# A change to a kernel

A Trainium2 kernel in raw Bass. Each change is traced through the code before it is run; then its result is given, and at the end why.

## The inputs

From the reference program:

~~~python
D_MODEL = 1024
BATCH = 1
SEQ = 512
DEPTH = 1
D_MIX = D_MODEL
N_GROUPS = 4
GROUP = D_MIX // N_GROUPS
HEAD_DIM = 64
LRU_BLOCKS = GROUP // HEAD_DIM
LRU_BLOCK_DIM = GROUP // LRU_BLOCKS
LRU_CONV = 4
LRU_C = 8.0
SC_CONV = 3
FOX_HEADS = GROUP // HEAD_DIM
NSA_HEADS = GROUP // HEAD_DIM
CMP_LEN = 32
CMP_STRIDE = 16
CMP_HIDDEN = 128
SLC_BLOCK = 64
SLC_TOPK = 16
WINDOW = 512
Q_BLOCK = 128
REL_BUCKETS = 32
REL_MAX_DIST = 128
D_FF = ((8 * D_MODEL // 3 + 255) // 256) * 256
NEG_INF = -1e30
BIG = 1e30
RMS_EPS = 1e-6
C_LRU_X = 0
C_LRU_G = C_LRU_X + GROUP
C_SC_B = C_LRU_G + GROUP
C_SC_C = C_SC_B + GROUP
C_SC_X = C_SC_C + GROUP
C_FOX_Q = C_SC_X + GROUP
C_FOX_K = C_FOX_Q + GROUP
C_FOX_V = C_FOX_K + GROUP
C_FOX_F = C_FOX_V + GROUP
C_NSA_Q = C_FOX_F + FOX_HEADS
C_NSA_KV = C_NSA_Q + GROUP
C_NSA_G = C_NSA_KV + 6 * HEAD_DIM
N_IN = C_NSA_G + 3 * NSA_HEADS
DEPTH_2 = 2
GRID_W = 64
CTX_LEN = 256
N_AB_LAYERS = (DEPTH_2 + 1) // 2
N_C_LAYERS = DEPTH_2 // 2
def setup_inputs(seed=0):
    out = dict(first_inputs(seed))
    for name, value in second_inputs(seed + 1).items():
        if name != "x":
            out[name + "_2"] = value
    return out
def setup_inputs(seed=0):
    import zlib
    import numpy as np
    out = dict(_drawn_inputs(seed))
    spreads = {}
    factors = {'lru_b_gates': 5.811,
     'fox_qk_norm': 3.736,
     'nsa_qk_norm': 3.867,
     'nsa_gate_bias': 8.0,
     'norm_ffn': 3.215,
     'norm1_g_2': 3.195,
     'rw_w2_2': 5.145,
     'rw_ln_w_2': 24.126,
     'rw_ln_b_2': 55.111,
     'mla_g_qa_2': 8.0,
     'mla_w_q_up_2': 2.976,
     'mla_g_kva_2': 6.112,
     'mla_g_q_2': 8.0,
     'mla_g_k_2': 8.0,
     'gqa_g_q_2': 8.0,
     'gqa_g_k_2': 8.0,
     'norm2_g_2': 3.938,
     'rw_k_k_2': 4.29,
     'router_b_2': 4.476}
    for name, (base, spread) in spreads.items():
        noise = np.random.default_rng([zlib.crc32(name.encode()), seed]).standard_normal(out[name].shape)
        drawn = base * np.exp(spread * noise) if base else spread * noise
        out[name] = jnp.asarray(drawn.astype(out[name].dtype))
    for name, factor in factors.items():
        out[name] = (out[name] * factor).astype(out[name].dtype)
    return out
~~~

## The kernel

This version passes the check below. Parts that the changes do not touch are left out, as marked.

~~~python
from contextlib import ExitStack, nullcontext
import numpy as np
import concourse.bass as bass
from concourse import mybir
P = 128
F32 = mybir.dt.float32
F32R = mybir.dt.float32r
U32 = mybir.dt.uint32
I32 = mybir.dt.int32
ALU = mybir.AluOpType
ACT = mybir.ActivationFunctionType
AX_X = mybir.AxisListType.X
D = 1024
KT = D // P
# ... lines 15 to 51 left out
        self.kern = k
# ... lines 53 to 67 left out
    def tensor(self, pe):
        pass
# ... lines 70 to 86 left out
    def n(self):
        return len(self.order)
    def take(self, n):
        first = self.n
        self.order += range(self.at, self.at + n)
        self.at += n
        return first
    def hold(self):
        first = self.n
        self.order += [None] * SLOTS
        return first
    def take_listed(self, entries, skip):
        first = self.n
        self.order += entries
        self.at += skip
        return first
def segments(tokens):
# ... lines 104 to 109 stand in the diff
        self.gain, self.ones, self.shift, self.parts = gain, ones, shift, parts
        self.first, self.end = segs[0][0], segs[-1][1]
        self.W = W = 256 if len(segs) == 2 else P
        self.blocks = [(a, a + W) for a in range(self.first, self.end, W)]
        self.runs = [(a, b, (a - self.first) // W, (b - a) // W) for a, b in segs]
        self.width = tiles // group * W
        self.squares = [self.count(f"norm_squares_{x}", n) for x, n in
                        (("act", tiles - len(self.by_vector)), ("dve", len(self.by_vector)))]
        self.sums, self.roots = self.count("norm_sums", 1), self.count("norm_roots", 1)
        self.inverses, self.spread = self.count("norm_inverses", 1), self.count("norm_spread", 1)
        self.scaled = self.count("norm_scaled", tiles)
        self.ready = self.count("norm_shifted", tiles) if shift is not None else self.scaled
        if parts is not None:
            self.rounded = self.count("operand_rounded", tiles)
    @property
    def by_vector(self):
        return [t for t in range(self.tiles) if t % 3 == 2]
    def sum_bank(self, j, g, n=1):
        return self.kern.ps[0][32 * j:32 * j + 32, g * self.W:(g + n) * self.W]
    def root(self, lo, hi):
        return self.kern.rstd[lo:hi, 0, 0:self.width]
    def tensor(self, pe):
        t_, ident = self.nc.tensor, self.kern.ident
        for t in range(self.tiles):
            s, base = self.squares[t in self.by_vector]
            pe.wait_ge(s, base + (self.by_vector.index(t) if t in self.by_vector else t - t // 3) + 1)
            for j, (a, b) in enumerate(self.blocks):
# ... lines 137 to 148 stand in the diff
            if t not in self.by_vector:
                s_.activation(self.dst[:, t, toks], self.src[:, t, toks], ACT.Square).then_inc(self.squares[0][0], 1)
        act.wait_ge(self.sums[0], self.sums[1] + 1)
        n = 32 * len(self.blocks)
        s_.activation(self.root(0, n), self.kern.ps[0][0:n, 0:self.width], ACT.Sqrt,
                      bias=self.kern.eps[0:n, 0:1]).then_inc(self.roots[0], 1)
        for t in range(self.tiles):
            if self.shift is not None:
                act.wait_ge(self.scaled[0], self.scaled[1] + t + 1)
                for a, b, _, _ in self.runs:
                    last = s_.activation(self.dst[:, t, a:b], self.dst[:, t, a:b], ACT.Identity, bias=self.shift(t, a))
                act.drain().then_inc(self.ready[0], 1)
            elif self.parts is not None:
                act.wait_ge(self.scaled[0], self.scaled[1] + t + 1)
            if self.parts is not None:
                s_.activation(self.parts[0][:, t, :], self.dst[:, t, toks], ACT.Copy).then_inc(self.rounded[0], 1)
    def rest(self, eng, me, t):
# ... lines 166 to 176 left out
        dve.wait_ge(self.spread[0], self.spread[1] + 1)
        for t in range(self.tiles):
            g = t // self.group
            for a, b, j, n in self.runs:
                shape = lambda x: x.rearrange("p (n w) -> p n w", n=n)
                v.scalar_tensor_tensor(out=shape(self.dst[:, t, a:b]), in0=shape(self.src[:, t, a:b]), scalar=self.gain(t, a),
                                       in1=self.kern.psum[:, 4 + j:4 + j + n, g * W:(g + 1) * W], op0=ALU.mult, op1=ALU.mult)
            dve.drain().then_inc(self.scaled[0], 1)
        if self.parts is not None:
            for t in range(self.REST_BY_POOL, self.tiles):
                self.rest(v, dve, t)
    def gpsimd(self, pool):
        if self.parts is not None:
            for t in range(self.REST_BY_POOL):
                self.rest(self.nc.gpsimd, pool, t)
class Split(Stage):
    def __init__(self, k, src, hi, lo, tiles=KT):
# ... lines 194 to 199 stand in the diff
    def vector(self, dve):
        for t in range(self.tiles):
            dve.wait_ge(self.rounded[0], self.rounded[1] + t + 1)
            self.nc.vector.tensor_tensor(out=self.lo[:, t, :], in0=self.src[:, t, :], in1=self.hi[:, t, :].bitcast(F32),
                                         op=ALU.subtract)
class Project(Stage):
    def __init__(self, k, src, segs, tiles, out, at, gate=None, heads=False):
        super().__init__(k)
        self.src, self.segs, self.tiles, self.out, self.gate, self.heads = src, segs, tiles, out, gate, heads
        self.items = -(-tiles // 2)
        self.first = k.ring.take(self.items)
        self.w_hi = k.part_r(at, 2, KT, P)
        k.tally.claim("weights_used", self.items)
        self.groups = [(t, s) for t in range(tiles) for s in segs]
        self.rounded, self.split = self.count("tile_rounded", tiles), self.count("tile_split", tiles)
        self.summed = self.count("tile_summed", len(self.groups))
        self.moved = [self.count(f"tile_moved_{e}", (len(self.groups) + 1 - e) // 2) for e in (0, 1)]
# ... lines 217 to 222 left out
    def tensor(self, pe):
        hi, lo = self.src
        for n, (t, (a, b)) in enumerate(self.groups):
            if n % len(self.segs) == 0:
                pe.wait_ge(self.split[0], self.split[1] + t + 1)
            if n >= 8:
                s, base = self.moved[n % 2]
                pe.wait_ge(s, base + (n - 8) // 2 + 1)
            w_hi, w_lo = self.w_hi[:, t % 2], self.tile_weights(self.kern.slots_r, t)
            passes = [(w, x, kt) for kt in range(KT) for w, x in ((w_hi, hi), (w_hi, lo), (w_lo, hi))]
            for i, (w, x, kt) in enumerate(passes):
                last = self.nc.tensor.matmul(self.bank(n), w[:, kt, :], x[:, kt, a:b], start=(i == 0),
                                             stop=(i == len(passes) - 1))
            last.then_inc(self.summed[0], 1)
            if n % len(self.segs) == len(self.segs) - 1 and (t % 2 or t == self.tiles - 1):
                pe.drain().then_inc(self.tally.sem("weights_used"), 1)
# ... lines 239 to 292 left out
    def tensor(self, pe):
        n = 0
        for i, cols in enumerate(self.cols):
            w = self.kern.slot_ready(pe, self.first + i).rearrange("p (k c) -> p k c", k=KT)
            for t in self.token_tiles:
                if n >= 4:
                    pe.wait_ge(self.moved[0], self.moved[1] + n - 3)
                for kt in range(KT):
                    last = self.nc.tensor.matmul(self.bank(n), self.src[:, kt, t * P:(t + 1) * P], w[:, kt, 0:cols],
                                                 start=(kt == 0), stop=(kt == KT - 1))
                last.then_inc(self.summed[0], 1)
                n += 1
            pe.drain().then_inc(self.tally.sem("weights_used"), 1)
# ... lines 306 to 337 left out
    def tensor(self, pe):
        nc, kern, ns = self.nc, self.kern, self.ns
        def body(i, chunks):
            units = [(c, s) for c in range(chunks) for s in range(ns)]
            def weights(item, **shape):
                pe.wait_ge(self.split[0], i * 6 + (self.split[1] + item - self.first + 1))
                return [w.rearrange("p (k c) -> p k c", **shape) for w in
                        (kern.w_hi[:, item % 3, :], kern.slots_r[:, item % SLOTS, :])]
            def products(bank, w, x, n):
                for k in range(n):
                    for j, (p, q) in enumerate(((0, 0), (0, 1), (1, 0))):
                        last = nc.tensor.matmul(bank, w(p, k), x(q, k), start=(k == j == 0), stop=(k == n - 1 and j == 2))
                return last
            def gate_up(v):
                c, s = units[v]
                a, b = self.segs[s]
                u = i * (2 * ns) + v
                for which in (0, 1):
                    w = weights(self.item(chunks, c, which), k=KT)
                    for ft in (0, 1):
                        if which == 0:
                            pe.wait_ge(self.raw[0], u * 2 + (self.raw[1] + ft - 1))
                        last = products(self.gu_bank(which, ft)[:, 0:b - a], lambda p, k: w[p][:, k, ft * P:(ft + 1) * P],
                                        lambda q, k: self.src[q][:, k, a:b], KT)
                        if which:
                            last.then_inc(self.gu[0], 1)
                if s == ns - 1:
                    pe.drain().then_inc(self.tally.sem("weights_used"), 2)
            def down(v):
                c, s = units[v]
                a, b = self.segs[s]
                u = i * (2 * ns) + v
                w = weights(self.item(chunks, c, 2), k=2)
                pe.wait_ge(self.hid[0], u * 2 + (self.hid[1] + 2))
                for n in range(KT):
                    pe.wait_ge(self.added[0], u * 8 + (self.added[1] + n - (1 if n < 2 else 2)))
                    products(kern.ps[5 + n % 3][:, 0:b - a], lambda p, k: w[p][:, k, n * P:(n + 1) * P],
                             lambda q, k: kern.hidden[q][:, v % 2, k, 0:b - a], 2).then_inc(self.down[0], 1)
                if s == ns - 1:
                    pe.drain().then_inc(self.tally.sem("weights_used"), 1)
            gate_up(0)
            for v in range(1, len(units)):
                gate_up(v)
                down(v - 1)
            down(len(units) - 1)
        self.turns(pe, body)
    def scalar(self, act):
        nc, kern, ns = self.nc, self.kern, self.ns
# ... lines 386 to 414 left out
        nc, kern, ns = self.nc, self.kern, self.ns
# ... lines 416 to 490 left out
class HeadNorm(Stage):
    def __init__(self, k, units, d, work, eps=None):
# ... lines 493 to 495 left out
        widths = sorted({x.shape[-1] for x, _ in units})
# ... lines 497 to 517 left out
        x = self.units[n][2]
        return self.squares[0:self.d, n % 4, 0:x.shape[-1]]
    def bank(self, n):
        return self.kern.ps[2 + n % 6]
    def scalar(self, act):
        nc, kern = self.nc, self.kern
        nc.scalar.activation(self.ident_r, kern.ident, ACT.Copy).then_inc(self.hot[0], 1)
        for g, w in enumerate(self.widths):
            for n, (ug, j, x, _) in enumerate(self.units):
                if ug == g and n % 2 == 0:
                    if n >= 4:
                        act.wait_ge(self.sum[0], self.sum[1] + n - 3)
                    nc.scalar.activation(self.square_of(n), x, ACT.Square).then_inc(self.sq[0][0], 1)
            act.wait_ge(self.sum[0], self.sum[1] + self.ends(g))
            nc.scalar.activation(self.root_of(g), kern.ps[g][:, 0:w], ACT.Sqrt, bias=self.eps[:, 0:1],
                                 scale=1.0 / self.d).then_inc(self.root[0], 1)
        for g, w in enumerate(self.widths):
            act.wait_ge(self.inv[0], self.inv[1] + g + 1)
# ... lines 536 to 541 stand in the diff
            w, last = self.widths[g], len(self.groups[g]) - 1
# ... lines 543 to 548 stand in the diff
            if j == 0:
                pe.wait_ge(self.lo[0], self.lo[1] + g + 1)
            if n >= 6:
                pe.wait_ge(self.done[0], self.done[1] + n - 5)
            w, r = self.widths[g], self.row(j)
            hot = self.ident_r[:, r:r + 1].broadcast_to([P, P])
            for part in (0, 1):
# ... lines 556 to 561 stand in the diff
            if n % 2:
                if n >= 4:
                    dve.wait_ge(self.sum[0], self.sum[1] + n - 3)
                v.tensor_tensor(out=self.square_of(n), in0=x, in1=x, op=ALU.mult).then_inc(self.sq[1][0], 1)
        for g, w in enumerate(self.widths):
            dve.wait_ge(self.root[0], self.root[1] + g + 1)
            v.reciprocal(self.root_of(g), self.root_of(g)).then_inc(self.inv[0], 1)
            dve.drain()
            dve.wait_ge(self.hi[0], self.hi[1] + g + 1)
            v.tensor_tensor(out=self.parts[:, g, 1, 0:w], in0=self.root_of(g), in1=self.parts[:, g, 0, 0:w].bitcast(F32),
                            op=ALU.subtract).then_inc(self.lo[0], 1)
        for n, (g, j, x, gain) in enumerate(self.units):
            dve.wait_ge(self.spread[0], self.spread[1] + n + 1)
            v.scalar_tensor_tensor(out=x, in0=x, scalar=gain, in1=self.bank(n)[0:d, 0:self.widths[g]], op0=ALU.mult,
                                   op1=ALU.mult).then_inc(self.done[0], 1)
class HeadNormOne(Stage):
    def __init__(self, k, units, ones, d, eps=None):
        super().__init__(k)
# ... lines 580 to 587 left out
        nc, kern, d = self.nc, self.kern, self.d
# ... lines 589 to 602 left out
    def tensor(self, pe):
        kern, d = self.kern, self.d
        for n, (x, _) in enumerate(self.units):
            w = x.shape[-1]
            pe.wait_ge(self.sq[0], self.sq[1] + n + 1)
            if n >= 4:
                pe.wait_ge(self.root[0], self.root[1] + n - 3)
            self.nc.tensor.matmul(kern.ps[n % 4][0:d, 0:w], self.ones, kern.scratch[0:d, n % 2, 0:w],
                                  start=True, stop=True).then_inc(self.sum[0], 1)
    def vector(self, dve):
        kern, d = self.kern, self.d
        for n, (x, gain) in enumerate(self.units):
            r = kern.scratch[0:d, 2 + n % 2, 0:x.shape[-1]]
            dve.wait_ge(self.root[0], self.root[1] + n + 1)
            self.nc.vector.reciprocal(r, r)
            dve.drain()
            self.nc.vector.scalar_tensor_tensor(out=x, in0=x, scalar=gain, in1=r, op0=ALU.mult,
                                                op1=ALU.mult).then_inc(self.done[0], 1)
class Rope(Stage):
    def __init__(self, k, units, rot_t, cos, sin, d):
        super().__init__(k)
        self.units, self.rot_t, self.cos, self.sin, self.d = units, rot_t, cos, sin, d
        self.rot = self.count("rope_rotated", len(units))
        self.scaled = self.count("rope_scaled", len(units))
        self.done = self.count("rope_done", len(units))
# ... lines 628 to 638 stand in the diff
                pool.wait_ge(self.done[0], self.done[1] + n - 3)
            self.nc.gpsimd.tensor_tensor(out=self.straight(n), in0=x, in1=self.cos, op=ALU.mult).then_inc(self.scaled[0], 1)
    def vector(self, dve):
        v, d = self.nc.vector, self.d
        def rotated(n):
            dve.wait_ge(self.rot[0], self.rot[1] + n + 1)
            t = self.kern.ps[n % 4][0:d, :]
            v.tensor_tensor(out=t, in0=t, in1=self.sin, op=ALU.mult)
            dve.drain()
        rotated(0)
        for n, x in enumerate(self.units):
            if n + 1 < len(self.units):
                rotated(n + 1)
            dve.wait_ge(self.scaled[0], self.scaled[1] + n + 1)
            v.tensor_tensor(out=x, in0=self.straight(n), in1=self.kern.ps[n % 4][0:d, :], op=ALU.add).then_inc(self.done[0], 1)
class Attention(Stage):
    def __init__(self, k, d, keys, kv_heads, per_kv, q_tiles, q, key, value, out, bias=None, factor=None, add=False, ada=None, ada_at=0):
# ... lines 656 to 672 left out
    def tensor(self, pe):
        nc, kern = self.nc, self.kern
        pt = kern.psum[:, 4:6, :].rearrange("p a b -> p (a b)")
        def scores(hk, u, par):
            pe.wait_ge(self.staged[0], u + (self.staged[1] + 1))
            s = self.s_psum(par)
            for a in range(0, self.keys, 512):
                b = min(a + 512, self.keys)
                last = nc.tensor.matmul(s[:, a:b], kern.q_stage[0:self.d, par, :], self.key(hk, a, b),
                                        start=True, stop=True)
            last.then_inc(self.scores[0], 1)
        def turn(hk, ahead):
            for v, (h, t, u, par) in enumerate(self.units(hk)):
                pe.wait_ge(self.exped[0], u + (self.exped[1] + 1))
                pe.wait_ge(self.copied[0], u + self.copied[1])
                for i, n in self.kts:
                    last = nc.tensor.transpose(pt[0:n, i * P:i * P + P], self.probs[:, par, i * P:i * P + n],
                                               kern.ident)
                last.then_inc(self.turned[0], 1)
                if ahead or v + 2 < self.per:
                    scores(hk + (v + 2) // self.per, u + 2, par)
                if self.ada is not None:
                    self.ada.products(pe, self.ada_at + u)
                    if self.ada_at + u:
                        self.ada.turn(pe, self.ada_at + u - 1)
                    if self.ada_at + u == self.ada.n - 1:
                        self.ada.turn(pe, self.ada_at + u)
                pe.wait_ge(self.copied[0], u + (self.copied[1] + 1))
                pe.wait_ge(self.outed[0], u + (self.outed[1] - 1))
                for i, n in self.kts:
                    last = nc.tensor.matmul(kern.ps[6 + par][:, 0:HD], self.probs_t[0:n, par, i * P:(i + 1) * P],
                                            self.value(i, n, hk), start=(i == 0), stop=(i == len(self.kts) - 1))
                last.then_inc(self.pv[0], 1)
        scores(0, 0, 0)
        scores(0, 1, 1)
        if self.ada is not None:
            for hk in range(self.hk):
                turn(hk, hk < self.hk - 1)
            return
        with pe.Fori(0, self.hk - 1) as hk:
            turn(hk, True)
        turn(self.hk - 1, False)
# ... lines 715 to 720 left out
        nc, kern = self.nc, self.kern
# ... lines 722 to 750 left out
        nc, kern = self.nc, self.kern
# ... lines 752 to 796 left out
class PairAttention(Stage):
# ... lines 798 to 814 left out
    def score_bank(self, u):
        groups, keys, _ = self.units[u]
# ... lines 817 to 824 left out
    def tensor(self, pe):
        t_, kern, U = self.nc.tensor, self.kern, len(self.units)
        def scores(u):
            pe.wait_ge(self.staged[0], self.staged[1] + self.needs(u))
            groups, keys, _ = self.units[u]
# ... lines 830 to 835 left out
        def turn(u):
# ... lines 837 to 841 left out
            for i in self.key_tiles(u):
                last = t_.transpose(self.turned_bank(u)[:, i * P:(i + 1) * P], self.probs[:, u % 2, i * P:(i + 1) * P], kern.ident)
# ... lines 844 to 863 left out
        t_.transpose(kern.ps[0][0:U, 0:P], self.sums, kern.ident).then_inc(self.inv_turned[0], 1)
        pe.wait_ge(self.inv_moved[0], self.inv_moved[1] + 1)
        pe.wait_ge(self.outed[0], self.outed[1] + U // 2)
        for g, (pairs, _) in enumerate(self.groups):
            for i, p in enumerate(pairs):
                for e in (0, 1):
                    hot = kern.ident[0:U, 2 * p + e:2 * p + e + 1].broadcast_to([U, 64])
# ... lines 871 to 876 left out
    def scalar(self, act):
        s_, U = self.nc.scalar, len(self.units)
        def exponentials(u):
# ... lines 880 to 882 left out
            groups, keys, _ = self.units[u]
# ... lines 884 to 899 left out
        v, kern, U = self.nc.vector, self.kern, len(self.units)
# ... lines 901 to 922 left out
class Turn(Stage):
# ... lines 924 to 928 left out
    def tensor(self, pe):
        for n, (blocks, _) in enumerate(self.groups):
            if n >= 4:
                pe.wait_ge(self.moved[0], self.moved[1] + n - 3)
            for i, x in enumerate(blocks):
                last = self.nc.tensor.transpose(self.kern.ps[n % 4][:, i * P:(i + 1) * P], x, self.kern.ident)
            last.then_inc(self.turned[0], 1)
# ... lines 936 to 1006 left out
    def tensor(self, pe):
        pe.wait_ge(self.v[0], self.v[1] + 1)
        for n in range(4):
            last = self.nc.tensor.matmul(self.kern.ps[n][:, :], self.kern.const("lru_wg", n * P, P),
                                         self.xc[:, n % 2, :], start=True, stop=True)
        last.then_inc(self.p[0], 1)
# ... lines 1013 to 1033 left out
class FoxRows(Stage):
# ... lines 1035 to 1038 left out
    def tensor(self, pe):
        for t in range(SEQ // P):
            last = self.nc.tensor.transpose(self.kern.ps[0][0:4, t * P:(t + 1) * P], self.toks[:, t, 396:400],
                                            self.kern.ident)
        last.then_inc(self.turned[0], 1)
    def scalar(self, act):
        act.wait_ge(self.turned[0], self.turned[1] + 1)
        self.nc.scalar.activation(self.rows, self.kern.ps[0][0:4, :], ACT.Copy)
class Scale(Stage):
    def __init__(self, k, items):
        super().__init__(k)
        self.items = items
    def vector(self, dve):
        for dst, src, factor in self.items:
            self.nc.vector.tensor_scalar(dst, src, factor, None, ALU.mult)
class FoxGates(Stage):
    def __init__(self, k, f, q_rows, k_rows, work):
        super().__init__(k)
        self.f, self.q_rows, self.k_rows = f, q_rows, k_rows
        self.x, self.e, self.c = (work[0:4, n * SEQ:(n + 1) * SEQ] for n in range(3))
        self.one = work[0:4, 3 * SEQ:4 * SEQ]
# ... lines 1060 to 1065 stand in the diff
        v.tensor_scalar(self.f, self.f, self.kern.const("fox_fb", 0)[0:4, :], None, ALU.add)
        dve.drain()
        v.tensor_scalar(self.x, self.f, -1.0, None, ALU.mult)
        dve.drain()
        v.tensor_tensor(out=self.x, in0=self.x, in1=self.f, op=ALU.max)
        v.tensor_scalar(self.f, self.f, 0.0, None, ALU.min)
        dve.drain().then_inc(self.v[0], 1)
        dve.wait_ge(self.a[0], self.a[1] + 1)
        v.tensor_tensor(out=self.f, in0=self.f, in1=self.e, op=ALU.subtract)
        dve.drain()
        v.tensor_tensor_scan(self.c, self.one, self.f, 0.0, ALU.mult, ALU.add)
        dve.drain()
        v.tensor_scalar(self.x, self.c, -1.0, None, ALU.mult)
        dve.drain().then_inc(self.v[0], 1)
    def scalar(self, act):
        s = self.nc.scalar
        act.wait_ge(self.v[0], self.v[1] + 1)
        s.activation(self.e, self.x, ACT.Exp, scale=-1.0)
# ... lines 1084 to 1092 left out
class Compress(Stage):
    def __init__(self, k, xk, xv, w1, w2, pos, kc, vc, work):
        super().__init__(k)
        self.x, self.w1, self.w2, self.pos, self.kc, self.vc = (xk, xv), w1, w2, pos, kc, vc
        n = CMP_LEN * 32
        self.blocks = [work[j * HD:(j + 1) * HD, 0:n].rearrange("p (l n) -> p l n", n=32) for j in (0, 1)]
        self.hid = [work[:, n + j * 32:n + (j + 1) * 32] for j in (0, 1)]
        self.v = self.count("compress_blocks", 2)
        self.p = self.count("compress_summed", 4)
        self.a = self.count("compress_hidden", 2)
    def vector(self, dve):
        v = self.nc.vector
        for j in (0, 1):
            for l in range(CMP_LEN):
                x = self.x[j][:, l:l + CMP_STRIDE * (N_CMP - 1) + 1:CMP_STRIDE]
                last = v.tensor_scalar(self.blocks[j][:, l, 0:N_CMP], x, self.pos[:, j * CMP_LEN + l:j * CMP_LEN + l + 1],
                                       None, ALU.add)
            last.then_inc(self.v[0], 1)
        dve.wait_ge(self.p[0], self.p[1] + 4)
        v.tensor_copy(self.kc, self.kern.ps[2][0:HD, 0:N_CMP])
# ... lines 1113 to 1123 stand in the diff
                 stop=True).then_inc(self.p[0], 1)
        pe.wait_ge(self.a[0], self.a[1] + 2)
        t.matmul(self.kern.ps[3][0:N_CMP, 0:HD], self.hid[1][:, 0:N_CMP], self.w2[:, 1, :], start=True,
                 stop=True).then_inc(self.p[0], 1)
    def scalar(self, act):
        for j in (0, 1):
            act.wait_ge(self.p[0], self.p[1] + j + 1)
            self.nc.scalar.activation(self.hid[j][:, 0:N_CMP], self.kern.ps[j][:, 0:N_CMP],
                                      ACT.Gelu_apprx_tanh).then_inc(self.a[0], 1)
class NsaGates(Stage):
    def __init__(self, k, gates):
        super().__init__(k)
        self.gates = gates
        self.v = self.count("nsa_biased", 1)
        self.a = self.count("nsa_gates", 1)
    def vector(self, dve):
        for t in range(SEQ // P):
            last = self.nc.vector.tensor_tensor(out=self.gates[:, t, :], in0=self.gates[:, t, :],
# ... lines 1142 to 1151 left out
        self.kern, self.nc, self.tally = k, k.nc, k.tally
# ... lines 1153 to 1220 left out
class LocalProject(Stage):
# ... lines 1222 to 1229 left out
    def tensor(self, pe):
        for n, (pairs, _) in enumerate(self.groups):
            if n >= 8:
                s, base = self.moved[n % 2]
                pe.wait_ge(s, base + (n - 8) // 2 + 1)
            for i, (w, x) in enumerate(pairs):
                last = self.nc.tensor.matmul(self.bank(n), w, x, start=(i == 0), stop=(i == len(pairs) - 1))
            last.then_inc(self.summed[0], 1)
# ... lines 1238 to 1253 left out
        self.p, self.tiles, self.mu, self.tmp, self.tanh, self.sigm = p, tiles, mu, tmp, tanh, sigm
# ... lines 1255 to 1272 left out
class WkvPrep(Stage):
# ... lines 1274 to 1279 left out
        self.sigmoids = self.count("wkv_sigmoids", n)
        self.squares = self.count("norm_squares_act", 4)
        self.sums = self.count("norm_sums", 1)
        self.roots = self.count("norm_roots", 1)
        self.inverses = self.count("norm_inverses", 1)
        self.spread = self.count("head_spread", 8)
        self.normed = self.count("head_normed", 8)
        self.first = k.ring.hold()
        k.tally.claim("weights_used", SLOTS)
    SEGS = ((0, CTX), (CTX, ALLTOK))
    def bank(self, i):
        a, b = self.SEGS[self.items[i][3]]
        return self.kern.ps[i % 4][:, 0:b - a]
    def sum_bank(self, s):
        a, b = self.SEGS[s]
        return self.kern.ps[4 + s][0:32, 0:b - a]
    def spread_bank(self, i):
        a, b = self.SEGS[i % 2]
# ... lines 1298 to 1303 stand in the diff
                last = t.matmul(self.sum_bank(s), w.head_rows[:, c * 32:(c + 1) * 32], w.sq[:, c, a:b], start=(c == 0),
                                stop=(c == 3))
        last.then_inc(self.sums[0], 1)
        for i, (kind, c, d, s) in enumerate(self.items):
            if i >= 4:
                pe.wait_ge(self.sigmoids[0], self.sigmoids[1] + i - 3)
            a, b = self.SEGS[s]
            lora, x = ((w.w2, w.w1), (w.a2, w.a1))[kind]
            t.matmul(self.bank(i), lora[64 * d:64 * d + 64, c * P:(c + 1) * P], x[64 * d:64 * d + 64, a:b], start=True,
                     stop=True).then_inc(self.logits[0], 1)
            if i == 7:
# ... lines 1315 to 1320 stand in the diff
        a, b = self.SEGS[j % 2]
        self.nc.tensor.matmul(self.spread_bank(j), self.w.head_spread[0:32, j // 2 * P:(j // 2 + 1) * P],
                              self.w.root[0:32, a:b], start=True, stop=True).then_inc(self.spread[0], 1)
    def scalar(self, act):
        s_, w = self.nc.scalar, self.w
        for c in range(4):
            s_.activation(w.sq[:, c, :], w.k[:, c, :], ACT.Square, scale=w.csts[:, c * 8 + 4:c * 8 + 5]).then_inc(
                self.squares[0], 1)
        act.wait_ge(self.sums[0], self.sums[1] + 1)
        for s, (a, b) in enumerate(self.SEGS):
            last = s_.activation(w.root[0:32, a:b], self.sum_bank(s), ACT.Sqrt, bias=w.tiny[0:32, :])
        last.then_inc(self.roots[0], 1)
        for slot in range(SLOTS):
            self.kern.slot_ready(act, self.first + slot)
        for i, (kind, c, d, s) in enumerate(self.items):
            act.wait_ge(self.logits[0], self.logits[1] + i + 1)
            a, b = self.SEGS[s]
# ... lines 1338 to 1367 left out
class Wkv(Stage):
# ... lines 1369 to 1418 left out
    def tensor(self, pe):
        t, w, psum = self.nc.tensor, self.w, self.kern.psum
        ident = self.kern.ident
        corners = ((0, 0), (1, 1), (0, 1), (1, 0))
        def step(n):
# ... lines 1424 to 1442 left out
            for bank, x in ((7, w.vc), (4, w.bt), (5, w.kt)):
                for c in range(4):
                    last = t.transpose(psum[:, bank, c * P:(c + 1) * P], x[:, c * P:(c + 1) * P], ident)
# ... lines 1446 to 1533 left out
        s, w, psum = self.nc.scalar, self.w, self.kern.psum
# ... lines 1535 to 1686 left out
class RwkvOut(Stage):
# ... lines 1688 to 1694 left out
        self.sums = self.count("norm_sums", n)
        self.squares = self.count("norm_squares_dve", n)
        self.variances = self.count("variance_sums", n)
        self.roots = self.count("norm_roots", n)
    def parts(self, n):
        c, (a, b) = self.units[n]
        return c, b - a, [x[:, c, a:b] for x in (self.y, self.ks, self.r, self.v_, self.g)] + [self.tmp[:, n % 2, 0:b - a]]
    def bank(self, n, i):
        return self.kern.ps[n % 2 * 3 + i][:, 0:self.parts(n)[1]]
    def tensor(self, pe):
        t = self.nc.tensor
        def variance(n):
            pe.wait_ge(self.squares[0], self.squares[1] + n + 1)
            t.matmul(self.bank(n, 2), self.mean_ones, self.parts(n)[2][5], start=True,
                     stop=True).then_inc(self.variances[0], 1)
        for n in range(len(self.units)):
            _, _, (y, ks, r, v, g, tmp) = self.parts(n)
# ... lines 1712 to 1719 stand in the diff
            act.wait_ge(self.variances[0], self.variances[1] + n + 1)
            self.nc.scalar.activation(self.parts(n)[2][5], self.bank(n, 2), ACT.Sqrt,
                                      bias=self.eps).then_inc(self.roots[0], 1)
    def vector(self, dve):
        e = self.nc.vector
        def keys(n):
            c, _, (y, ks, r, v, g, tmp) = self.parts(n)
            e.scalar_tensor_tensor(out=ks, in0=ks, scalar=self.vecs[:, 8 + c:9 + c], in1=r, op0=ALU.mult, op1=ALU.mult)
            dve.drain().then_inc(self.keys[0], 1)
        def centre(n):
            c, _, (y, ks, r, v, g, tmp) = self.parts(n)
            dve.wait_ge(self.sums[0], self.sums[1] + n + 1)
            e.tensor_tensor(out=y, in0=y, in1=self.bank(n, 0), op=ALU.subtract)
            e.tensor_tensor(out=ks, in0=v, in1=self.bank(n, 1), op=ALU.mult)
            dve.drain()
            e.tensor_tensor(out=tmp, in0=y, in1=y, op=ALU.mult)
            dve.drain().then_inc(self.squares[0], 1)
        def finish(n):
            c, _, (y, ks, r, v, g, tmp) = self.parts(n)
# ... lines 1739 to 1761 left out
class MoeViews:
    CONSTS = (("upper", P), ("ones", P), ("lanes", P), ("before4", 16), ("before16", 256), ("thresholds", 5), ("jump0", 16),
              ("first_slot", 16), ("tile_slot", 27), ("overflow_no", 11), ("token_6", 12), ("token_4", 8))
    def __init__(self, k, n):
        self.n, self.over = n, 2 * n - 1
        self.tiles = N_EXP + self.over
# ... lines 1768 to 1772 left out
        width = sum(c for _, c in self.CONSTS)
        self.consts = k.part(20608, width)
        at, view = 0, {}
        for name, cols in self.CONSTS:
            view[name] = self.consts[:, at:at + cols]
# ... lines 1778 to 1786 left out
class MoeFront(Stage):
    def __init__(self, k, h, parts, dst, segs, gate, tiles, rw, rb, m):
        super().__init__(k)
        self.h, self.tiles, self.rw, self.rb, self.m = h, tiles, rw, rb, m
# ... lines 1791 to 1829 left out
        self.q, self.pos, self.both = take(e), take(e), take(2 * e)
# ... lines 1831 to 1842 left out
    def tensor(self, pe):
        t, kern, n, m, W = self.nc.tensor, self.kern, self.n, self.m, self.W
# ... lines 1845 to 1852 left out
        def token_scores():
            pe.wait_ge(self.copied[0], self.copied[1] + 1)
            for i in range(n):
                last = t.transpose(kern.ps[5][:, i * N_EXP:(i + 1) * N_EXP], self.turned_scores[:, i * P:(i + 1) * P],
                                   kern.ident[0:N_EXP, 0:N_EXP])
            last.then_inc(self.turned[0], 1)
        def row_tile(i):
# ... lines 1860 to 1862 left out
            for kt in range(KT):
                last = t.transpose(self.row_banks(i)[kt // 4][:, kt % 4 * P:(kt % 4 + 1) * P],
                                   self.h[:, kt, tile * P:(tile + 1) * P], kern.ident)
# ... lines 1866 to 1936 left out
        s_, kern, n, W = self.nc.scalar, self.kern, self.n, self.W
# ... lines 1938 to 1975 left out
        v, n, m, ps = self.nc.vector, self.n, self.m, self.kern.ps
# ... lines 1977 to 2050 left out
        before = self.gt[:, 0:256].rearrange("p (a b) -> p a b", a=N_EXP)
# ... lines 2052 to 2112 left out
class SparseExperts(Stage):
# ... lines 2114 to 2148 left out
    def tensor(self, pe):
        nc, kern, T = self.nc, self.kern, self.T
        ps = kern.ps
        def tokens(t):
# ... lines 2153 to 2157 left out
            for kt in range(KT):
                last = nc.tensor.transpose(ps[2 + kt // 4][:, kt % 4 * P:(kt % 4 + 1) * P],
                                           self.tok[:, t % 3, kt * P:(kt + 1) * P], kern.ident)
# ... lines 2161 to 2174 left out
        def hidden(t):
# ... lines 2176 to 2178 left out
            for j in (0, 1):
                last = nc.tensor.transpose(ps[4][:, j * P:(j + 1) * P], self.h[:, t % 2, j * P:(j + 1) * P], kern.ident)
# ... lines 2181 to 2202 left out
        nc, ps, T = self.nc, self.kern.ps, self.T
# ... lines 2204 to 2234 left out
        nc, ps, T = self.nc, self.kern.ps, self.T
# ... lines 2236 to 2287 left out
class Combine(Stage):
    def __init__(self, k, m, tiles, dst, gate):
        super().__init__(k)
        self.m, self.tiles, self.dst, self.gate, self.n = m, tiles, dst, gate, len(tiles)
# ... lines 2292 to 2331 left out
    def tensor(self, pe):
        for u in range(self.n // 2):
            if u >= 2:
                pe.wait_ge(self.added[0], self.added[1] + u - 1)
            for half in (0, 1):
                i = 2 * u + half
                pe.wait_ge(self.joined[0], self.joined[1] + i + 1)
                for kt in range(KT):
                    last = self.nc.tensor.transpose(self.bank(u, kt)[:, half * P:(half + 1) * P],
                                                    self.rows[:, 0, i, kt * P:(kt + 1) * P], self.kern.ident)
            last.then_inc(self.turned[0], 1)
ARENA = 24000
class Kernel:
    def __init__(self, nc, ctx, A):
# ... lines 2346 to 2352 left out
        self.psum = ctx.enter_context(nc.psum_tensor("psum", [P, 8, 512], F32))
        self.ps = [self.psum[:, i, :] for i in range(8)]
# ... lines 2355 to 2359 left out
        self.x_t = sb("x_t", [P, KT, ALLTOK])
        self.h_t, self.h_r = sb_twice("h_t", [P, KT, ALLTOK])
        self.consts = sb("consts", [P, A["consts"].shape[1]])
        self.arena, self.arena_r = sb_twice("arena", [P, ARENA])
        self.rstd = sb("rstd", [P, 4, 512])
        self.scratch = self.rstd
        self.small = sb("small", [P, 24])
        self.mod_all = sb("mod_all", [P, 256])
        self.h_flat = self.h_t[:, :, :].rearrange("p a b -> p (a b)")
        self.stat = sb("stat", [P, 16])
        self.row_max, self.neg_max = self.stat[:, 0:2], self.stat[:, 2:4]
        self.row_sum, self.row_inv = self.stat[:, 4:6], self.stat[:, 6:8]
        self.q_stage = sb("q_stage", [P, 2, P])
        self.ada_rows = self.h_t[:, 0:2, 0:256]
        self.c_pad = self.h_t[:, 2, 0:256].rearrange("p (k c) -> p k c", k=KT)
        self.cond, self.cond_sig = self.h_t[:, 3, 0:16], self.h_t[:, 3, 16:32]
        c = self.const
        self.ident, self.eps, self.one = c("ident", 0, P), c("eps", 0), c("one", 0)
# ... lines 2378 to 2383 stand in the diff
        pe.wait_ge(self.tally.sem(f"slot_{item % SLOTS}_loaded"), turn * 16 + 16 * (item // SLOTS + 1))
        return self.slot(item)
    def part_r(self, at, *dims):
        return self.part(at, *dims, arena=self.arena_r)
    def part(self, at, *dims, parts=P, arena=None):
        n = int(np.prod(dims))
        assert at + n <= ARENA, (at, dims)
        v = (self.arena if arena is None else arena)[0:parts, at:at + n]
        if len(dims) == 1:
            return v
        names = "abc"[:len(dims)]
        return v.rearrange(f"p ({' '.join(names)}) -> p {' '.join(names)}", **{x: d for x, d in zip(names[1:], dims[1:])})
    def attention_buffers(self, at, keys):
        self.biased = self.part(at, 2, keys)
        self.probs = self.part(at + 2 * keys, 2, keys)
        self.probs_t = self.part(at + 4 * keys, 2, max(keys, P))
        return at + 4 * keys + 2 * max(keys, P)
    def block_one(self):
# ... lines 2402 to 2405 left out
        FromHbm(self, [(self.consts[:, :], A["consts"]), (x[:, :, lat], A["x"]), (self.cond, A["c"])])
# ... lines 2407 to 2482 left out
    def block_two(self):
# ... lines 2484 to 2548 left out
        w.strict, w.incl, w.first_low, w.first_up, w.eye = (const(CHUNK) for _ in range(5))
# ... lines 2550 to 2558 left out
        w.en, w.bt, w.kt, w.vc, w.kd, w.s = (take(512) for _ in range(6))
        rows_at = at[0]
        w.br, w.kr, w.vr = (take(512) for _ in range(3))
# ... lines 2562 to 2615 left out
    def moe(self, segs, gain, shift, gate, layer):
# ... lines 2617 to 2621 left out
        tiles = list(range(segs[0][0] // P, ALLTOK // P))
# ... lines 2623 to 2625 left out
        self.stages[-1].beside([(m.consts, self.A["moe_consts"])])
# ... lines 2627 to 2635 left out
def build(nc, A, out):
    with ExitStack() as ctx:
# ... lines 2638 to 2649 left out
        def _(sp):
# ... lines 2651 to 2674 left out
        def _(pe):
# ... lines 2676 to 2680 left out
        def _(act):
# ... lines 2682 to 2686 left out
        def _(dve):
# ... lines 2688 to 2692 left out
        def _(pool):
# ... lines 2694 to 2701 left out
def fmaj(v, tiles=None):
# ... lines 2703 to 2756 left out
def host_block_one(i):
# ... lines 2758 to 2776 left out
    consts = [
        ("ident", np.eye(P)), ("eps", np.full((P, 1), EPS)), ("one", np.ones((P, 1))),
# ... lines 2779 to 2810 left out
    return items, consts, extra
# ... lines 2812 to 2830 left out
def host_block_two(i):
# ... lines 2832 to 2854 left out
    consts = [
# ... lines 2856 to 2894 left out
    return items, consts, extra
def kernel(**inputs):
# ... lines 2897 to 2900 left out
    arrays = {"weights": np.concatenate(items1 + items2), "consts": pack_consts(consts1 + consts2), **extra1, **extra2}
# ... lines 2902 to 2914 left out
~~~

## The check

Each version is built for the chip and then run in the instruction-level simulator with its race detector on. The run must end, and the outputs must be finite and agree with the reference within bounds. A version can fail by a data race, a semaphore race, a deadlock, NaN or inf, wrong values, a read of memory that it has not written, or a refusal by the build. The simulator fills memory that was never written with NaN and refuses most reads of bytes that still belong to an earlier tile. The race detector takes semaphore waits and drains, with what follows from them, as order. Queue order serves between TensorE's matmuls and transposes, except in the row-tile case below; on another engine it does not order a compute instruction's write after an earlier compute instruction's read, whatever the distance. It also counts as data races, when nothing orders them, two engines on one PSUM bank and 32-partition quadrant, reads included; two matmuls from different row tiles of one tiling mode into one bank and quadrant; and two Pool instructions in which different Q7 cores both read or both write the same 16 partitions, the cores being counted from each operand's start partition. A wait on an engine's compute instruction covers its earlier compute instructions. Most reads of SBUF or PSUM bytes last written under another tensor's name are refused, padding included.

## Change 1, to the kernel above

~~~diff
--- before.py
+++ after.py
@@ -104,6 +104,7 @@
     return [(0, CTX), (CTX, ALLTOK)] if tokens == ALLTOK else [(CTX, ALLTOK)]
 class Norm(Stage):
     REST_BY_POOL = 5
+    WARM_ROOT, WARM_END = 8, 20
     def __init__(self, k, src, dst, tiles, group, segs, gain, ones, shift=None, parts=None):
         super().__init__(k)
         self.src, self.dst, self.tiles, self.group = src, dst, tiles, group
@@ -137,12 +138,14 @@
                 last = t_.matmul(self.sum_bank(j, t // self.group), self.ones[:, 0:32], self.dst[:, t, a:b],
                                  start=(t % self.group == 0), stop=(t % self.group == self.group - 1))
         pe.drain().then_inc(self.sums[0], 1)
+        self.kern.warm(self.kern.ps[7], self.WARM_ROOT)
         pe.wait_ge(self.inverses[0], self.inverses[1] + 1)
         for j in range(len(self.blocks)):
             rows = slice(32 * j, 32 * j + 32)
             t_.matmul(self.kern.ps[4 + j][:, 0:self.width], ident[rows, 32 * j:32 * j + 1].broadcast_to([32, P]),
                       self.root(32 * j, 32 * j + 32), start=True, stop=True)
         pe.drain().then_inc(self.spread[0], 1)
+        self.kern.warm(self.kern.ps[7], self.WARM_END if self.tiles == KT else 0)
     def scalar(self, act):
         s_, toks = self.nc.scalar, slice(self.first, self.end)
         for t in range(self.tiles):
@@ -194,6 +197,8 @@
         super().__init__(k)
         self.src, self.hi, self.lo, self.tiles = src, hi, lo, tiles
         self.rounded = self.count("operand_rounded", tiles)
+    def tensor(self, pe):
+        self.kern.warm(self.kern.ps[7], 16)
     def scalar(self, act):
         for t in range(self.tiles):
             self.nc.scalar.activation(self.hi[:, t, :], self.src[:, t, :], ACT.Copy).then_inc(self.rounded[0], 1)
@@ -536,6 +541,7 @@
             nc.scalar.activation(self.parts[:, g, 0, 0:w], self.root_of(g), ACT.Copy).then_inc(self.hi[0], 1)
     def tensor(self, pe):
         kern, d = self.kern, self.d
+        kern.warm(kern.ps[7], 4)
         for n, (g, j, x, _) in enumerate(self.units):
             s, base = self.sq[n % 2]
             pe.wait_ge(s, base + n // 2 + 1)
@@ -543,6 +549,8 @@
             r, at = j // 4, 32 * (j % 4)
             self.nc.tensor.matmul(kern.ps[g][at:at + 32, 0:w], kern.const("one_of_63", 31 - r, 32)[0:d, :],
                                   self.square_of(n), start=(r == 0), stop=(j + 4 > last)).then_inc(self.sum[0], 1)
+            kern.warm(kern.ps[7], 1)
+        kern.warm(kern.ps[7], 16)
         for n, (g, j, x, _) in enumerate(self.units):
             if n == 0:
                 pe.wait_ge(self.hot[0], self.hot[1] + 1)
@@ -556,6 +564,7 @@
                 last = self.nc.tensor.matmul(self.bank(n)[:, 0:w], hot, self.parts[:, g, part, 0:w], start=(part == 0),
                                              stop=(part == 1))
             last.then_inc(self.spread[0], 1)
+        kern.warm(kern.ps[0], 12)
     def vector(self, dve):
         v, kern, d = self.nc.vector, self.kern, self.d
         for n, (g, j, x, _) in enumerate(self.units):
@@ -628,11 +637,13 @@
     def straight(self, n):
         return self.kern.scratch[0:self.d, n % 4, :]
     def tensor(self, pe):
+        self.kern.warm(self.kern.ps[7], 4)
         for n, x in enumerate(self.units):
             if n >= 4:
                 pe.wait_ge(self.done[0], self.done[1] + n - 3)
             self.nc.tensor.matmul(self.kern.ps[n % 4][0:self.d, :], self.rot_t, x, start=True,
                                   stop=True).then_inc(self.rot[0], 1)
+            self.kern.warm(self.kern.ps[7], 1)
     def gpsimd(self, pool):
         for n, x in enumerate(self.units):
             if n >= 4:
@@ -1060,6 +1071,8 @@
         self.v = self.count("fox_vector", 2)
         self.a = self.count("fox_scalar", 1)
         self.stored = self.count("fox_rows_stored", 64)
+    def tensor(self, pe):
+        self.kern.warm(self.kern.ps[7], 20)
     def vector(self, dve):
         v = self.nc.vector
         v.memset(self.one, 1.0)
@@ -1113,11 +1126,14 @@
         v.tensor_copy(self.vc, self.kern.ps[3][0:N_CMP, 0:HD])
     def tensor(self, pe):
         t = self.nc.tensor
+        self.kern.warm(self.kern.ps[7], 16)
         for j in (0, 1):
             pe.wait_ge(self.v[0], self.v[1] + j + 1)
             for l in range(CMP_LEN):
                 last = t.matmul(self.kern.ps[j][:, 0:N_CMP], self.w1[j][:, l, :], self.blocks[j][:, l, 0:N_CMP],
                                 start=(l == 0), stop=(l == CMP_LEN - 1))
+                if l % 8 == 7:
+                    self.kern.warm(self.kern.ps[7], 2)
             last.then_inc(self.p[0], 1)
         pe.wait_ge(self.a[0], self.a[1] + 1)
         t.matmul(self.kern.ps[2][0:HD, 0:N_CMP], self.w2[:, 0, :], self.hid[0][:, 0:N_CMP], start=True,
@@ -1298,6 +1314,7 @@
         return self.kern.ps[6 + i % 2][:, 0:b - a]
     def tensor(self, pe):
         t, w = self.nc.tensor, self.w
+        self.kern.warm(self.kern.ps[7], 8)
         for c in range(4):
             pe.wait_ge(self.squares[0], self.squares[1] + c + 1)
             for s, (a, b) in enumerate(self.SEGS):
@@ -1315,6 +1332,7 @@
                 pe.wait_ge(self.inverses[0], self.inverses[1] + 1)
             if 7 <= i <= 28 and i % 3 == 1:
                 self.spread_one(pe, i // 3 - 2)
+            self.kern.warm(self.kern.ps[7 if i < 7 else 5], 1)
     def spread_one(self, pe, j):
         if j >= 2:
             pe.wait_ge(self.normed[0], self.normed[1] + j - 1)
@@ -1712,8 +1730,10 @@
             pe.wait_ge(self.keys[0], self.keys[1] + n + 1)
             t.matmul(self.bank(n, 0), self.mean_ones, y, start=True, stop=True)
             t.matmul(self.bank(n, 1), self.sum_ones, ks, start=True, stop=True).then_inc(self.sums[0], 1)
+            self.kern.warm(self.kern.ps[7], 4)
             if n:
                 variance(n - 1)
+                self.kern.warm(self.kern.ps[7], 4)
         variance(len(self.units) - 1)
     def scalar(self, act):
         for n in range(len(self.units)):
@@ -2378,6 +2398,9 @@
     def const(self, name, at, n=1):
         off = CONST_AT[name]
         return self.consts[:, off + at:off + at + n]
+    def warm(self, bank, n):
+        for _ in range(n):
+            self.nc.tensor.matmul(bank[:, 0:P], self.ident, self.consts[:, 0:P], start=True, stop=True)
     def slot(self, item):
         return self.slots[:, item % SLOTS, :]
     def slot_ready(self, pe, item, turn=0):
~~~

### Trace

1. Hunks in order.
- Norm gains `WARM_ROOT, WARM_END = 8, 20`.
- Norm.tensor adds 8 dummy matmuls into `ps[7]` after the sums drain, and 20 more (if `tiles == KT`) after the spread drain.
- Split gains a `tensor` with 16 into `ps[7]`.
- HeadNorm.tensor adds 4 at the start, 1 per unit and 16 after the sums into `ps[7]`, then 12 into `ps[0]` at the end.
- Rope adds 4, then 1 per unit, into `ps[7]`.
- FoxGates gains 20 into `ps[7]`.
- Compress adds 16, then 2 per eight `l`, into `ps[7]`.
- WkvPrep adds 8 into `ps[7]`, then one per item into `ps[7]` (i < 7) or `ps[5]`.
- RwkvOut adds 4 and 4 into `ps[7]`.
- Kernel gains `warm`. No semaphore is added anywhere.

2. The helper. `matmul(bank[:, 0:P], self.ident, self.consts[:, 0:P], start=True, stop=True)` takes F32 [128,128] operands from SBUF and writes an F32 PSUM output of 128 columns, 512 bytes, inside one 2 KiB bank. That is legal for TensorE. It writes all four quadrants, columns 0 to 127. With `start=True` it clears the written-bits of the whole bank, as the Trainium skill's PSUM page says, so a group open in that bank would be spoiled. It waits on nothing and signals nothing. Each call site must therefore have its bank free on the other engines.

3. Norm, geometry. `self.W = W = 256 if len(segs) == 2 else P`. The function `segments` returns `[(0, CTX), (CTX, ALLTOK)]` or only `[(CTX, ALLTOK)]`. CTX is 256, and the latent segment has 512 tokens, so ALLTOK is 768.
- Two segments: W = 256, blocks start at 0, 256 and 512, giving j = 0, 1, 2.
- One segment: W = 128, blocks start at 256, 384, 512 and 640, giving j = 0 to 3.

The sums go to `ps[0]`, rows 32j. The spread goes to `self.kern.ps[4 + j][:, 0:self.width]`, so banks 4, 5, 6 with two segments and banks 4, 5, 6, 7 with one.

4. Norm, first warm (8 into `ps[7]`). Is bank 7 in use within the stage at that point? The sums are in `ps[0]`, and the spread to `ps[7]` comes later on the same queue. TensorE order places the warm writes before the spread matmul, whose `start=True` overwrites them. The row-tile clause concerns two row tiles of one tiling mode; a full 128-row matmul followed by a 32-row one is not that. Within the stage this place is clear.

5. Norm, second warm (20 into `ps[7]`). Is bank 7 being read by VectorE then? The sequence on PE is: spread matmul j = 3 writes `ps[7][:, 0:128]`; `pe.drain().then_inc(self.spread[0], 1)`; then twenty matmuls on `ps[7][:, 0:128]` at once. VectorE does `dve.wait_ge(self.spread[0], self.spread[1] + 1)` and then, for each t, reads `in1=self.kern.psum[:, 4 + j:4 + j + n, g * W:(g + 1) * W]`.

For one segment `self.runs` holds (256, 768, 0, 4), since (768-256)//128 = 4, so the read is `psum[:, 4:8, 0:128]` when g = 0. That includes bank 7, columns 0 to 127: exactly the bytes that warm overwrites.

With tiles = 8, trips t = 0, t = 4 and t = 7 read the same four banks whenever t // group is 0. Nothing on PE waits for `scaled` before the warm matmuls. The spread increment orders the reads after the spread, and the warm matmuls after the spread too, but leaves warm and reads unordered with each other. It is a PE write against a DVE read of one bank and quadrant.

6. Does a one-segment Norm with `tiles == KT` exist? The constructor call in `block_one` is left out. The printed lines point to it: the code has a distinct W = P arm, the first `FromHbm` of `block_one` loads only `x[:, :, lat]` of x, SEQ is 512, and `moe` takes `segs` whose first start may be non-zero, with constants for both 6 and 4 token tiles (`token_6`, `token_4`). D = 1024 gives KT = 8 tiles of model width. A latent-only norm over the model width is what `block_one` needs. The finding stands on that.

For values, bank 7 would afterwards hold ident.T @ consts[:, 0:128] instead of the reciprocal root for tokens 640 to 767, so wrong numbers are also possible; the unordered access is met first.

7. HeadNorm. Sums are in `ps[g]`, spread in `ps[2 + n % 6]`, banks 2 to 7. The `ps[7]` warms precede the spread of n = 5, which is the first to touch bank 7, on the same queue. The one after each sum matmul is in bank 7, not in an open sum group, provided g is not 7; `bank(n)` starts at 2, so g is 0 or 1. The final warm uses `ps[0]`: ACT reads `kern.ps[g]` for the root, and PE has passed `pe.wait_ge(self.lo[0], self.lo[1] + g + 1)`, with lo after inv after root. This one is closed by that wait.

8. Rope uses `ps[n % 4]` for PE and DVE; bank 7 is untouched. Compress uses banks 0 to 3; its warm inside the accumulation over l goes to bank 7, whose zero region is not bank j, so the open group survives. FoxGates' printed vector and scalar lines use SBUF only; Split's likewise.

9. WkvPrep. Sums are in `ps[4]` and `ps[5]`, logits in `ps[i % 4]`, spread in `ps[6 + j % 2]`. Up to i = 6 the warm hits bank 7 before any spread. At i = 7 PE waits `inverses`, which follows ACT's Sqrt reads of banks 4 and 5, then `spread_one(pe, 0)` writes bank 6, and the warm goes to bank 5. At i = 10, j = 1 uses bank 7 while the warm stays in bank 5. No clash appears. The care taken here to leave bank 7 is missing in Norm.

10. RwkvOut uses banks n % 2 * 3 + i, at most 5. Bank 7 is free within the stage. Whether a preceding stage's readers of bank 7 are done when PE enters a stage depends on the left-out lines of `build`. The first warm reads `ident` after Norm's own waits; the consts load wait is left out too.

11. Weighing. The certain-looking fault is Norm's twenty trailing matmuls into bank 7 for a latent-only norm, unordered with VectorE's reads of `psum[:, 4:8]`. The detector should report it as a data race in an early norm, ahead of any comparison of values. The remaining doubt is the unseen constructor call. The forecast is a data race.

Verdict before the run: it fails with a data race (chance of passing: 7 in 100).

### Result

The version failed with a data race.

~~~text
PsumBankConflict: PSUM bank conflict (core 0): DVE READ(psum) and the earlier PE WRITE(psum) both use PSUM bank 7, partitions 0-31, and nothing orders them: the earlier instruction is PE instruction #49 and engine DVE is only synchronized with PE instructions through #44.
Prior Instruction I-1231 :  PE Matmult out=[dt.float32@psum_set+3584:[[4096, 128], [1, 128]]] in=[dt.float32@consts_set:[[1950, 128], [1, 128]], dt.float32@consts_set:[[1950, 128], [1, 128]]] start_tensor_calc=True stop_tensor_calc=True tile_size=(128, 128) tile_position=(0, 0) 
Current Instruction I-21983 : DVE TensorScalarPtr wait:S[norm_spread]>=1 out=[dt.float32@h_t_set+256:[[6144, 128], [1, 512]]] in=[dt.float32@x_t_set+256:[[6144, 128], [1, 512]], dt.float32@consts_set+450:[[1950, 128], [1, 1]], dt.float32@psum_set+2048:[[4096, 128], [512, 4], [1, 128]]] op0=AluOpType.mult reverse0=False op1=AluOpType.mult reverse1=False apply_transpose=False is_tensor_scalar_addr=False is_scalar_tensor_tensor=True is_tensor_tensor_scan=False negate_second_output=False 
~~~

## Trying a fix

Step 5 found this fault. The PE write at psum_set+3584, 7 * 512, is a WARM_END product in bank 7; the DVE read from psum_set+2048, four banks of 128 columns, waits only for norm_spread>=1, which covers PE #44 and not #49.

~~~diff
--- before.py
+++ after.py
@@ -146,5 +146,5 @@
                       self.root(32 * j, 32 * j + 32), start=True, stop=True)
         pe.drain().then_inc(self.spread[0], 1)
-        self.kern.warm(self.kern.ps[7], self.WARM_END if self.tiles == KT else 0)
+        self.kern.warm(self.kern.ps[0], self.WARM_END if self.tiles == KT else 0)
     def scalar(self, act):
         s_, toks = self.nc.scalar, slice(self.first, self.end)
~~~

Bank 0 lies outside the spread banks 4 to 7. Its only printed reader in Norm is the Sqrt on ACT, which precedes the inverses that PE has already waited for. The entry products of other stages into bank 7 rest on an ordering between stages; Rope and FoxRows, which read earlier results without waiting, make a barrier in build likely. The other warm places use banks free within their stages. A missing barrier is the main remaining risk. Chance of passing: 88 in 100.

The patched version passed the check.

The run confirms that the trailing products no longer meet an unordered reader; the patched version was not run on a chip. The patch cures the fault, keeps every warm matmul and adds no wait. That `inverses` follows the Sqrt reads of bank 0 rests on left-out lines, as does the barrier, a guess marked likely. The forecast's "banks free within their stages" is false: the spreads of HeadNorm and WkvPrep use bank 7, after its warm matmuls on PE, and HeadNorm's closing `ps[0]` relies on a wait.

## Why change 1 failed

The rule that decides the case is that two engines on one PSUM bank and quadrant need an order, reads included. It is the check's rule and also that of the Trainium skill's PSUM page. Before the change PE issued nothing into bank 7 within Norm after the spread increment. A chip would be harmed: a PE write that meets a Vector read of the same bank and quadrant at the same time raises `PSUM_COLLISION`, and factors not yet read are overwritten (not run).

The trace in hindsight. Step 5 decided it and holds. Step 6 inferred a latent-only norm from printed lines, the constructor call being left out; the run's four-bank read settles that. Step 4 holds too: the patched version keeps the first eight matmuls in bank 7 and passes. The stage boundaries in step 10 rest on left-out lines; the patched version keeps those calls, and the simulator accepts them. The second fault named in step 6, wrong factors in bank 7, is absent from the patched version, because the trailing matmuls write bank 0, whose sums have by then been used.

To carry over. When filler matmuls are added after the increment that releases a PSUM reader, list every bank that reader covers for each shape of the stage; a bank free with three blocks may be the fourth block's bank.
